# A change to a kernel

A Trainium2 kernel in Tile. Each change is traced through the code before it is run; then its result is given, and at the end why.

## The inputs

From the reference program:

~~~python
D_MODEL = 2048
BATCH = 1
SEQ = 128
DEPTH = 1
DEC_BATCH = 1
DEC_SEQ = 256
PAST_LEN = 128
GRID_W = 64
GLA_HEADS = 4
GLA_DK = 128
GLA_DV = 256
GLA_KEY_WIDTH = GLA_HEADS * GLA_DK
GLA_VAL_WIDTH = GLA_HEADS * GLA_DV
GLA_RANK = 16
GLA_TAU = 16.0
FOURIER_GROUPS = 4
FOURIER_GROUP_DIM = 256
FOURIER_WIDTH = FOURIER_GROUPS * FOURIER_GROUP_DIM
IN_COLS = 2 * GLA_KEY_WIDTH + 2 * GLA_VAL_WIDTH + 2 * GLA_RANK + FOURIER_WIDTH
FFN_HIDDEN = ((8 * D_MODEL + 3 * 256 - 1) // (3 * 256)) * 256
N_MOD = 6
EPS = 1e-6
kernel_name = "hybrid_gla_fnet_diffusion_step"
_drawn_inputs = setup_inputs
def setup_inputs(seed: int = 0) -> dict:
    key = jax.random.key(seed)
    ks = jax.random.split(key, 32)
    f32 = jnp.float32
    nrm = lambda i, shape, s: (jax.random.normal(ks[i], shape, f32) * s)
    gain = lambda i, shape: 1.0 + 0.05 * jax.random.normal(ks[i], shape, f32)
    st_shape = (DEC_BATCH, DEPTH, GLA_HEADS, GLA_DK, GLA_DV)
    return {
        'x_prompt': nrm(0, (BATCH, SEQ, D_MODEL), 1.0),
        'x_sample': nrm(1, (DEC_BATCH, DEC_SEQ, D_MODEL), 1.0),
        'state_gla_fwd': nrm(2, st_shape, 1.0),
        'state_gla_bwd': nrm(3, st_shape, 1.0),
        'c': nrm(4, (DEC_BATCH, D_MODEL), 1.0),
        'c_ctx': nrm(5, (D_MODEL,), 1.0),
        'w_ada': nrm(6, (DEPTH, D_MODEL, N_MOD * D_MODEL), D_MODEL ** -0.5),
        'b_ada': nrm(7, (DEPTH, N_MOD * D_MODEL), 0.02),
        'norm_pre_mix': gain(8, (DEPTH, D_MODEL)),
        'norm_post_mix': gain(9, (DEPTH, D_MODEL)),
        'norm_pre_ffn': gain(10, (DEPTH, D_MODEL)),
        'norm_post_ffn': gain(11, (DEPTH, D_MODEL)),
        'w_in': nrm(12, (DEPTH, D_MODEL, IN_COLS), D_MODEL ** -0.5),
        'w_a2_fwd': nrm(13, (DEPTH, GLA_RANK, GLA_KEY_WIDTH), GLA_RANK ** -0.5),
        'b_a_fwd': nrm(14, (DEPTH, GLA_KEY_WIDTH), 0.1),
        'w_a2_bwd': nrm(15, (DEPTH, GLA_RANK, GLA_KEY_WIDTH), GLA_RANK ** -0.5),
        'b_a_bwd': nrm(16, (DEPTH, GLA_KEY_WIDTH), 0.1),
        'gla_out_norm': gain(17, (DEPTH, GLA_HEADS, GLA_DV)),
        'w_br_gla': nrm(18, (DEPTH, GLA_VAL_WIDTH, D_MODEL), GLA_VAL_WIDTH ** -0.5),
        'w_br_four': nrm(19, (DEPTH, FOURIER_WIDTH, D_MODEL), FOURIER_WIDTH ** -0.5),
        'w_gate': nrm(20, (DEPTH, D_MODEL, 2 * D_MODEL), D_MODEL ** -0.5),
        'b_gate': nrm(21, (DEPTH, 2 * D_MODEL), 0.02),
        'w_out': nrm(22, (DEPTH, D_MODEL, D_MODEL), D_MODEL ** -0.5),
        'w_ffn_gate': nrm(23, (DEPTH, D_MODEL, FFN_HIDDEN), D_MODEL ** -0.5),
        'w_ffn_up': nrm(24, (DEPTH, D_MODEL, FFN_HIDDEN), D_MODEL ** -0.5),
        'w_ffn_down': nrm(25, (DEPTH, FFN_HIDDEN, D_MODEL), FFN_HIDDEN ** -0.5),
    }
def setup_inputs(seed=0):
    import zlib
    import numpy as np
    out = dict(_drawn_inputs(seed))
    spreads = {}
    factors = {'state_gla_fwd': 6.813, 'state_gla_bwd': 6.951, 'gla_out_norm': 3.031, 'b_gate': 8.0}
    for name, (base, spread) in spreads.items():
        noise = np.random.default_rng([zlib.crc32(name.encode()), seed]).standard_normal(out[name].shape)
        drawn = base * np.exp(spread * noise) if base else spread * noise
        out[name] = __import__('jax').numpy.asarray(drawn.astype(out[name].dtype))
    for name, factor in factors.items():
        out[name] = (out[name] * factor).astype(out[name].dtype)
    return out
~~~

## The kernel

This version passes the check below. Parts that the changes do not touch are left out, as marked.

~~~python
import math
from contextlib import ExitStack
import numpy as np
import concourse.bass as bass
import concourse.tile as tile
from concourse import mybir
from concourse._compat import with_exitstack
from concourse.masks import make_identity
F32 = mybir.dt.float32
F32R = mybir.dt.float32r
U32 = mybir.dt.uint32
U16 = mybir.dt.uint16
AF = mybir.ActivationFunctionType
ALU = mybir.AluOpType
PSUM = bass.MemoryType.PSUM
DRAM = bass.MemoryType.DRAM
ENG = mybir.EngineType
P = 128
D = 2048
KT = D // P
TC = 128
TL = 256
T = TC + TL
CH = 64
NH = 4
# ... lines 26 to 33 left out
G = 1024
# ... lines 35 to 42 left out
HC, HL = TC // 2 + 1, TL // 2 + 1
HT = HC + HL
HO = TC // 2 - 1 + TL // 2 - 1
C_CR = C_SEL3 + 96
D_CE, D_CS = 0, 129
D_CB = D_CS + 128
# ... lines 49 to 51 left out
D_SB = D_SA + HL
ND = D_SB + HC
NC = C_CR + ND
def _constants():
# ... lines 56 to 58 left out
    same = (j // CH) == (i // CH)
# ... lines 60 to 81 left out
    d[:, D_CS : D_CS + 128] = cs
# ... lines 83 to 89 left out
    d[:, D_TA + HC : D_TA + HT] = pt[TL][0][:P]
    d[0, D_TB + HC : D_TB + HT] = pt[TL][0][P]
    d[1 : 1 + HC, D_TB : D_TB + HC] = pt[TC][0][:HC]
    d[: HL - 2, D_SA : D_SA + HL] = pt[TL][1][1 : HL - 1]
    d[: HC - 2, D_SB : D_SB + HC] = pt[TC][1][1 : HC - 1]
    return c
@with_exitstack
def tile_step(ctx: ExitStack, tc: tile.TileContext, a, o):
    nc = tc.nc
    PE, ACT, DVE, POOL, SP = nc.tensor, nc.scalar, nc.vector, nc.gpsimd, nc.sync
    ctx.enter_context(nc.allow_non_contiguous_dma(reason="small column loads"))
    const = ctx.enter_context(tc.tile_pool(name="const", bufs=1))
    actp = ctx.enter_context(tc.tile_pool(name="actp", bufs=1))
    wp = ctx.enter_context(tc.tile_pool(name="wp", bufs=4))
    dram = ctx.enter_context(tc.tile_pool(name="dram", bufs=1, space=DRAM))
# ... lines 105 to 108 left out
    POOL.memset(eps_t, EPS)
    POOL.memset(ones, 1.0)
# ... lines 111 to 120 left out
    selr = const.tile([P, 64], F32, name="selr")
    tmp1 = const.tile([P, 1], F32, name="tmp1")
    ctx.enter_context(tc.manual_schedule(engines={ENG.PE, ENG.Activation, ENG.DVE, ENG.Pool}))
    segs = ((0, TC, 0), (TC, T, 1))
    def alloc_A():
        return tuple(actp.tile([P, KT, T], F32R, tag=f"A_{n}", name=f"A_{n}") for n in ("hi", "lo"))
    def alloc_r(t, name):
        return tuple(actp.tile([P, 8, T], F32R, tag=f"{t}_{n}", name=f"{name}_{n}") for n in ("hi", "lo"))
    def halves(t):
        tl = [actp.tile([P, 8, T], F32, tag=f"{t}_{n}", name=f"{t}{n}") for n in ("hi", "lo")]
        return lambda k: tl[k // 8][:, k % 8, :], tl
    def two(w, i):
        return [w[i, 0], w[i, 1]]
    srcs = [a["w_v"][k] for k in range(KT)]
    QK = (4, 5, 6, 7, 2, 3)
    GF, FO0 = 22, 24
    for i in QK:
        srcs += two(a["w_in"], i)
    kinds = {}
    for i in range(32):
        srcs += two(a["w_gate"], i)
        if i >= FO0:
            g, kh = divmod(i - FO0, 2)
            for n in range(2):
                kinds[len(srcs)] = f"p{n}"
# ... lines 146 to 152 stand in the diff
        mix_order.append(("a", i))
        if i % 2 == 0 and n_b < KT:
            mix_order.append(("b", n_b))
            n_b += 1
    for b, i in mix_order:
        if b == "o":
            srcs += two(a["w_in"], 8 + i)
        elif b == "b":
            kinds[len(srcs)] = "fold"
            srcs.append(a["w_br_four"][i])
        else:
            srcs.append(a["w_br_gla"][i])
    for i in range(KT):
        srcs += two(a["w_out"], i)
    HEAD = 3
    ffn_order = [(kind, 0, j) for j in range(FC) for kind in "gu"]
    def down_src(c, n, kh):
        return a["w_d"][c, 2 * n : 2 * n + 2, :, 512 * kh : 512 * kh + 512].rearrange("i p x -> p i x")
    first = [two(a["w_" + kind], j) for kind, _, j in ffn_order[:HEAD]]
    srcs += [f[g] for g in range(2) for f in first]
    for kind, _, j in ffn_order[HEAD:]:
        srcs += two(a["w_" + kind], j)
    srcs = iter(enumerate(srcs))
    raws, ready = [], []
    def load(raw=None):
        n, src = next(srcs, (0, None))
        if src is not None:
            kind = kinds.get(n)
            if kind == "p0":
                raw = fold_in[0].tile([P, G], F32, tag="rp0", name="rp0")
            elif raw is None:
                raw = wp.tile([P, G], F32, tag="raw", name="raw", bufs=2)
# ... lines 185 to 187 left out
    def fold(raw):
        ws = fold_in[0].tile([P, 2, 4, P], F32, tag="ws", name="ws")
        w = raw.rearrange("p (g i c) -> p i g c", g=4, i=2)
        DVE.tensor_add(ws[:, 0], w[:, 0], w[:, 1])
        DVE.tensor_sub(ws[:, 1], w[:, 1], w[:, 0])
        return ws.rearrange("p i g c -> p (i g c)")
    half_done = []
    def split(at=None, eng=DVE, hold=False, defer=None):
        if raws:
            raw, kind = raws.pop(0)
            if kind == "p0":
                first_of.append(raw)
                return
            if kind == "p1":
                r0 = first_of.pop()
                ws = fold_in[0].tile([P, G], F32, tag="ws", name="ws")
                DVE.tensor_add(ws, r0, raw)
                DVE.tensor_sub(r0, r0, raw)
                for x in (ws, r0):
# ... lines 207 to 217 left out
            def rest():
                ACT.copy(hi, raw)
# ... lines 220 to 229 left out
    def push(at=None, eng=DVE, hold=False):
# ... lines 231 to 238 left out
    def step(side):
        if side is not None:
            next(side, None)
    def gemm(dst, w, x, kts, n=P, n0=0, k0=0, first=True, last=True):
        for k in range(kts):
            for j, (wi, xi) in enumerate(((0, 0), (0, 1), (1, 0))):
# ... lines 245 to 248 left out
    def proj(pool, x, dst, side=None):
        p = pool.tile([P, T], F32, tag="mm", name="pmm")
        for g in range(2):
# ... lines 252 to 254 left out
            step(side)
    def paced(gen, rate):
        due = 0.0
        while True:
            due += rate[0]
            while due >= 1.0:
                due -= 1.0
                if next(gen, 1) is not None:
                    return
            yield
    def split_act(hi, lo, src):
        ACT.copy(hi, src)
        DVE.tensor_sub(lo, src, hi.bitcast(F32))
    def tok_sum(dst, *src):
        for t in range(3):
            for n, s in enumerate(src):
# ... lines 271 to 278 left out
        ACT.activation(dst, src, AF.Sqrt, bias=eps_t[:, 0:1], scale=scale)
        DVE.reciprocal(dst, dst)
    def rows(pool, dst, r, bufs=2):
# ... lines 282 to 284 left out
        PE.matmul(dst, ones, dg, start=True, stop=True)
    hf_d = dram.tile([P, KT, T], F32, name="hf_d")
    hT = alloc_A()
    psm = ctx.enter_context(tc.tile_pool(name="psm", bufs=3, space=PSUM))
    pss = ctx.enter_context(tc.tile_pool(name="pss", bufs=5, space=PSUM))
    with ExitStack() as s:
        pa = s.enter_context(tc.tile_pool(name="pa", bufs=1))
        spad = pa.tile([P, KT, 32], F32, name="spad")
        POOL.memset(spad, 0.0)
        pb = s.enter_context(tc.tile_pool(name="pb", bufs=2))
        slabs = {}
        def load_slab(kb):
            slabs[kb] = [pb.tile([P, KT // 2, 256], F32, tag="slab", name="slab", bufs=5) for _ in range(2)]
            for n, sl in enumerate(slabs[kb]):
# ... lines 299 to 304 left out
        def split_w(kb, defer):
# ... lines 306 to 308 left out
            if kb == 0:
                ACT.copy(hi, raw)
            split(defer=defer)
            if kb:
                ACT.copy(hi, raw)
            defer.append(lambda: DVE.tensor_sub(lo, raw, hi.bitcast(F32)))
            return take(), (hi, lo)
        xn, xnt = halves("C")
        for q in range(4):
            SP.dma_start(
                xnt[q // 2][:, 4 * (q % 2) : 4 * (q % 2) + 4, :], a["xT"][:, 4 * q : 4 * q + 4, :],
            )
        load_slab(0)
        SP.dma_start(cols, a["b_ada"])
        SP.dma_start(norms, a["norms"])
        cst = pa.tile([P, 2], F32, name="cstA")
        SP.dma_start(cst, a["consts"][:, C_SELS : C_SELS + 2])
        load_w(0)
        load_slab(1)
        load_w(1)
        wlr = pa.tile([P, KT, 32], F32, name="wlr")
        def load_later():
            SP.dma_start(wlr, a["w_lr"])
            SP.dma_start(coef[:, 0:2], a["consts"][:, C_COEF : C_COEF + 2])
            SP.dma_start(bgate, a["b_gate"])
            SP.dma_start(gnorm, a["gnorm"])
            SP.dma_start(selr, a["consts"][:, C_SELR : C_SELR + 64])
        def fold_h(kb):
            f, h = xn(kb), scr[:, kb % 8, :]
            for n, (e0, e1, c0, c1) in enumerate(((1, 128, TC + 1, T - 1), (HL + 1, HT - 1, 1, TC - 1))):
                m = e1 - e0
                up, down = h[:, c0 : c0 + m], h[:, c1 : c1 - m : -1]
                DVE.tensor_add(f[:, e0:e1], up, down)
                o0 = HT + n * (HL - 2)
                DVE.tensor_sub(f[:, o0 : o0 + m], up, down)
# ... lines 344 to 350 stand in the diff
        pgm = pss.tile([P, 512], F32, tag="side", name="pgm")
        pgv, pmod = pgm[:, 0:256], pgm[:, 256:264]
        px = pss.tile([P, T], F32, tag="side", name="px")
        def gemv(kb, ks=range(KT)):
            slab = slabs[kb]
            for k in ks:
                q = 32 * (k % 4)
                PE.matmul(
                    pgv[q : q + 32, :], spad[:, k, :], slab[k // (KT // 2)][:, k % (KT // 2), :],
                    start=k < 4, stop=k >= KT - 4,
                )
        def passes(w):
            return ((0, w[0]), (0, w[1]), (1, w[0]))
        def vprod(kb, w, parts, ts=range(3)):
            js = passes(w)
            tg = [(t, g) for t in ts for g in range(2)]
            if kb < KT - 1:
                order = [(j, t, g) for j in parts for t, g in tg]
            else:
                order = [(j, t, g) for t, g in tg for j in parts]
            for j, t, g in order:
                x_, w_ = js[j]
                PE.matmul(
                    pv[2 * t + g], hT[x_][:, kb, t * P : (t + 1) * P], w_[:, g * 512 : (g + 1) * 512],
                    start=kb == 0 and j == 0, stop=kb == KT - 1 and j == 2,
                )
        xacc = [pa.tile([P, T], F32, name=f"xacc{u}") for u in range(XU)]
        lracc = pa.tile([P, T], F32, name="lracc")
        def flush(acc, first, dst=None):
            if first:
                DVE.tensor_copy(acc, px)
            else:
                DVE.tensor_add(dst if dst is not None else acc, acc, px)
        def xprod(u, kb, w):
            def mm():
                for j, (x_, w_) in enumerate(passes(w)):
                    PE.matmul(px, w_[:, u * P : (u + 1) * P], hT[x_][:, kb, :], start=j == 0, stop=j == 2)
            return mm, lambda dst=None: flush(xacc[u], kb == 0, dst)
        def lrprod(kb):
            def mm():
                for q in range(4):
                    PE.matmul(
                        px[32 * q : 32 * q + 32, :], wlr[:, kb + q, :], scr[:, (kb + q) % 8, :], start=True, stop=True,
# ... lines 394 to 404 left out
        warm(px, spad, 11)
        for t in range(3):
            for n, q in enumerate(qs):
                PE.matmul(
                    px[:, t * P : t * P + 64], q[:, t * P : (t + 1) * P], ones[:, 0:64], start=n == 0, stop=n == 1,
                )
        gemv(0, range(KT // 2))
        DVE.tensor_scalar_mul(msx, px[:, 0:T:P], 1.0 / D)
# ... lines 413 to 418 left out
        ACT.copy(ev, pgv)
        for t in range(3):
            PE.matmul(px[:, t * P : (t + 1) * P], r0[:, t : t + 1].to_broadcast([P, P]), ident, start=True, stop=True)
        rstd = pa.tile([P, T], F32, name="rstdA")
        prev = None
        for kb in range(KT):
# ... lines 425 to 447 left out
            DVE.tensor_mul(xr, xn(kb), rstd if kb else px)
# ... lines 449 to 451 left out
            if kb:
                ev = pb.tile([P, 256], F32, tag="ev", name="ev")
                ACT.copy(ev, pgv)
# ... lines 455 to 485 left out
            else:
                ACT.copy(rstd, px)
# ... lines 488 to 503 left out
        qk = actp.tile([P, 8, T], F32, tag="C_hi", name="qk")
# ... lines 505 to 521 left out
    adap = ctx.enter_context(tc.tile_pool(name="adap", bufs=1))
    def ada_rest(todo):
        for m in todo:
            for half in range(2):
                acc = adap.tile([P, 2, 1024], F32, tag="adacc", name="adacc")
                for k in range(KT):
                    w = adap.tile([P, 1024], F32, tag="adaw", name="adaw", bufs=2)
# ... lines 529 to 538 left out
                pr = pss.tile([P, 256], F32, tag="side", name="pr")
# ... lines 540 to 546 left out
                ACT.copy(ev, pr)
                yield
                pt = pss.tile([P, 2, P], F32, tag="side", name="ptm")
# ... lines 550 to 555 left out
                bc = lambda v: v[:, 8 * half : 8 * half + 8].unsqueeze(2).to_broadcast([P, 8, 2])
# ... lines 557 to 564 left out
    rate = [1.0]
    ada_gen = ada_rest((2, 3, 4))
    ada = paced(ada_gen, rate)
    mid = ctx.enter_context(ExitStack())
    pk = mid.enter_context(tc.tile_pool(name="pk", bufs=1))
    wnr = pk.tile([P, 8, KT], F32, name="wnr")
    def gate_unit(i, side):
        def dst(p):
            g = pk.tile([P, T], F32, tag="gz", name="gz", bufs=2)
            ACT.activation(g, p, AF.Identity, bias=bgate[:, i : i + 1])
            SP.dma_start(gates_d[i], g)
        proj(psm, hT, dst, side)
    with ExitStack() as s:
        pg = s.enter_context(tc.tile_pool(name="pg", bufs=1))
        cg = actp.tile([P, 8 * T], F32R, tag="C_lo", name="cg")
        tri, a2, lr = cg[:, 0:512], cg[0:98, 768:1792], cg[0:98, 7 * T : 8 * T]
        part = pg.tile([P, 512], F32R, name="a2part")
        raw3 = [pg.tile([P, 768], F32, tag=t, name="raw3") for t in ("la", "lah", "lal")]
        SP.dma_start(raw3[0][:, 0:640], a["consts"][:, 0:640])
        SP.dma_start(raw3[0][:, 640:736], a["consts"][:, C_SEL3 : C_SEL3 + 96])
        for c in range(2):
            src = a["a2"][:, 512 * c : 512 * c + 512]
            for n in range(3):
                SP.dma_start(raw3[1 + c][32 * n : 32 * n + 32, 0:512], src[0:32])
            SP.dma_start(raw3[1 + c][96:98, 0:512], src[32:33].to_broadcast([2, 512]))
        mask = pg.tile([P, 2, CH], U32, name="mask")
        ss = pg.tile([P, 3, 4], F32, name="ss")
        def hf(c):
# ... lines 593 to 598 stand in the diff
                split_act(*out, src)
                return out
            def mm3(dst, w, x, first, last):
                for j, (wi, xi) in enumerate(((0, 0), (0, 1), (1, 0))):
                    PE.matmul(dst, w[wi], x[xi], start=first and j == 0, stop=last and j == 2)
            for h in range(NH):
                vh = [[v[:, t, h * DV : (h + 1) * DV] for v in vr] for t in range(3)]
                kr = pss.tile([P, 3, P], F32, tag="side", name="kr")
                for t in range(3):
                    PE.transpose(kr[:, t, :], kT[:, h, t * P : (t + 1) * P], ident)
                krs = pg.tile([P, 3, P], F32, tag="krs", name="krs")
# ... lines 610 to 615 stand in the diff
                    SP.dma_start(s0[d], a["s0"][d, h])
                if h == 0:
                    yield
                qin, kin, kcr, kout, dec = [], [], [], [], []
                z = [pss.tile([P, n, 2, P], F32, tag="side", name="z") for n in (2, 1)]
                for t in range(3):
                    PE.matmul(
                        z[t // 2][:, t % 2], lr[:, t * P : (t + 1) * P], a2[:, h * 2 * P : (h + 1) * 2 * P],
                        start=True, stop=True,
                    )
                yield
                la = pg.tile([P, 3, 2, P], F32, tag="la", name="la")
                lap = [la[:, 0:2], la[:, 2:3]]
                for n in range(2):
                    ACT.activation(lap[n], z[n], AF.Abs)
                ACT.activation(la, la, AF.Exp, scale=-1.0)
                ACT.activation(la, la, AF.Ln, bias=1.0)
                for n in range(2):
                    DVE.scalar_tensor_tensor(lap[n], z[n], 0.0, lap[n], op0=ALU.min, op1=ALU.subtract)
                lah, lal = (pg.tile([P, 3, 2, P], F32R, tag=t, name=t) for t in ("lah", "lal"))
                split_act(lah, lal, la)
                yield
                if h == 0:
                    yield
                    yield
                for d in range(2):
                    bT = pss.tile([P, T], F32, tag="side", name="bT")
                    for t in range(3):
                        for j, l in enumerate((lah, lal)):
# ... lines 645 to 648 left out
                    sx = pss.tile([P, 2, P], F32, tag="side", name="sx")
                    for j, l in enumerate((lah, lal)):
# ... lines 651 to 666 left out
                    DVE.tensor_mul(kc, chunks(ki)[:, :, d, :], tot.to_broadcast([P, 3, CH]))
# ... lines 668 to 670 left out
                    DVE.tensor_mul(dc, eb[:, e0 : e0 + 1], eb[:, e1 : e1 + 1])
                    qin.append(qi)
                    kin.append(ki)
                    kcr.append(kc)
                    kout.append(ko)
                    dec.append((tot, dc))
                    yield
                ats = []
                for d in range(2):
                    ats.append(pss.tile([P, 3, CH], F32, tag="side", name="at"))
                    for c in range(6):
                        cs = slice(c * CH, (c + 1) * CH)
                        PE.matmul(ats[d][hf(c), c // 2, :], kin[d][:, cs], qin[d][:, cs], start=True, stop=True)
                cr = pss.tile([P, 3, CH], F32, tag="side", name="cr")
                for t in range(3):
                    for d in range(2):
                        c = 2 * t + 1 - d
                        PE.matmul(
                            cr[hf(d), t, :], kcr[d][:, t, :], qin[d][:, c * CH : (c + 1) * CH], start=True, stop=True,
                        )
                for c in range(2):
                    DVE.copy_predicated(
                        att[hf(c), :, c * CH : (c + 1) * CH],
                        mask[hf(c), 0:1, :].to_broadcast([CH, 3, CH]), ats[0][hf(c)],
                    )
# ... lines 696 to 701 stand in the diff
                    DVE.tensor_add(v, v, am[hf(c)])
                for d in range(2):
                    ACT.copy(att[hf(d), :, (1 - d) * CH : (2 - d) * CH], cr[hf(d)])
                for d in range(2):
                    q2 = chunks(qin[d])[:, 1:3, 1 - d, :]
                    DVE.tensor_mul(q2, q2, dec[d][0][:, 1:3, :].to_broadcast([P, 2, CH]))
                yield
                kp = [split2((f"koh{d}", f"kol{d}"), kout[d]) for d in range(2)]
                apt = pg.tile([P, 2, 3, P], F32R, tag="la", name="ap")
                ap = [apt[:, 0], apt[:, 1]]
                split_act(*ap, att)
                yield
                qpt = [pg.tile([P, 2, 3, P], F32R, tag=t, name="qp") for t in ("lah", "lal")]
                qp = [[q[:, d] for q in qpt] for d in range(2)]
                for d in range(2):
                    split_act(*qp[d], qin[d].rearrange("p (t i) -> p t i", t=3))
                sp = [split2((f"s0h{d}", f"s0l{d}"), s0[d]) for d in range(2)]
                S = {}
                for d in range(2):
                    for n in range(2):
                        t = n * (1 + d)
                        dl = pss.tile([P, DV], F32, tag="side", name="dl")
                        mm3(dl, [k[:, n, :] for k in kp[d]], vh[t], True, True)
                        new = pg.tile([P, 1, DV], F32, tag=f"S{d}{n}", name="S")
                        if n == 0:
                            ACT.copy(new[:, 0, :], dl)
# ... lines 728 to 734 left out
                for t in range(3):
                    po = pss.tile([P, DV], F32, tag="side", name="po")
# ... lines 737 to 741 left out
                    ACT.copy(on(t, h), po.rearrange("p (a b) -> p a b", a=2))
# ... lines 743 to 748 left out
            for t in range(3):
                for h in range(NH):
                    z = on(t, h)
                    ACT.mul(z, z, rs[:, t, h : h + 1])
        def keep(t, i):
            return lambda p: ACT.copy(t[:, i, :], p)
        proj(psm, hT, keep(qk, QK[0]), ada)
        plr = pss.tile([P, T], F32, tag="side", name="plr")
        PE.matmul(plr[0:96, :], raw3[0][:, 640:736], qk[:, 7, :], start=True, stop=True)
        ACT.copy(lr[0:96], plr[0:96, :])
        DVE.tensor_sub(lr[64:96], plr[64:96, :], lr[64:96].bitcast(F32))
        POOL.memset(lr[96:98].bitcast(F32), 1.0)
        DVE.tensor_copy(tri, raw3[0][:, 0:512])
        DVE.tensor_copy(mask, raw3[0][:, C_MASK : C_MASK + 2 * CH].rearrange("p (a b) -> p a b", a=2))
        for c in range(2):
            dst = a2.rearrange("p (h d j) -> p d h j", d=2, j=P)[:, c]
            raw, up = (x.rearrange("p (h j) -> p h j", j=P) for x in (raw3[1 + c][0:98, 0:512], part[0:98]))
            ACT.copy(up, raw)
            DVE.tensor_scalar_mul(dst, up.bitcast(F32), coef[0:98, 1:2])
            DVE.scalar_tensor_tensor(dst, raw, coef[0:98, 0:1], dst.bitcast(F32), op0=ALU.mult, op1=ALU.add)
        gl = gla()
        def side():
            while True:
                next(gl, None)
                next(ada, None)
                yield
        sd = side()
        rate[0] = 1.0
# ... lines 777 to 785 stand in the diff
    four_d = dram.tile([KT, P, T], F32, name="four_d")
    with ExitStack() as s:
        pf_ = s.enter_context(tc.tile_pool(name="pdft", bufs=1))
        pw = 448
        cd = pf_.tile([P, ND], F32, name="cd")
        SP.dma_start(cd, a["consts"][:, C_CR:NC])
        d2 = pf_.tile([P, 2 * pw], F32R, name="d2")
        nyq = pf_.tile([P, 2, P], F32, name="nyq")
        POOL.memset(nyq, 0.0)
        bn = pf_.tile([P, HT], F32, name="bn")
        sx = s.enter_context(ExitStack())
        pxe = sx.enter_context(tc.tile_pool(name="pxe", bufs=1))
        fold_in.append(pxe)
        fx = actp.tile([P, 2, 4, T], F32, tag="C_lo", name="fx")
        def fetch(b):
            SP.dma_start(fx[:, b % 2], hf_d[:, 4 * b : 4 * b + 4, :])
        fetch(0)
        fetch(1)
        xe = pxe.tile([P, KT, 2, HT], F32R, name="xe")
        xo = alloc_r("B", "xo")
        wn4 = pxe.tile([P, G], F32, tag="ws", name="wn4")[:, 0 : 32 * KT].rearrange("p (k c) -> p k c", c=32)
        POOL.memset(wn4, 0.0)
        w01 = wnr.rearrange("p (g i) k -> p i k g", i=2)
        DVE.tensor_sub(wn4[:, :, 0:4], w01[:, 0], w01[:, 1])
        bnp = pss.tile([P, HT], F32, tag="side", name="bnp")
        def parts_of(b):
# ... lines 812 to 822 left out
        def folding():
            for b in range(4):
                parts_of(b)
                if b == 3:
                    ACT.copy(bn, bnp)
# ... lines 828 to 832 left out
                next(ada, None)
                yield
        sd = side()
        rate[0] = 0.5
        for i in range(GF, FO0):
            gate_unit(i, sd)
        cl = actp.tile([P, 6 * pw + HT], F32R, tag="C_lo", name="edT")
        pairs = [x[:, n * pw : n * pw + 2 * HT] for x, k in ((cl, 6), (d2, 2)) for n in range(k)]
        eT, dT = pairs[:4], pairs[4:]
        pnr = cl[:, 6 * pw :]
        fs = {}
        done = [0]
        def dft():
            def even(dst, stat):
                PE.matmul(dst, stat(0, P), cd[:, D_TA : D_TA + HT], start=True, stop=False)
                PE.matmul(dst, stat(1, HC + 1), cd[0 : HC + 1, D_TB : D_TB + HT], start=False, stop=True)
            def odd(dst, stat):
                for k, m, c0, o0, o1 in ((0, HL - 2, D_SA, HC, HT), (1, HC - 2, D_SB, 0, HC)):
                    PE.matmul(dst[:, o0:o1], stat(k, m), cd[0:m, c0 : c0 + o1 - o0], start=True, stop=True)
            for g in range(4):
                while done[0] < g + 1:
                    yield
                fe, fd = fs[g]
                xc = [pf_.tile([P, 2, 2, P], F32, tag=f"xc{m}", name="xc") for m in range(2)]
                px = pss.tile([P, 2, 129], F32, tag="side", name="px")
                cb = D_CB + 129 * g
# ... lines 859 to 870 stand in the diff
                for m, (x, part) in enumerate(((eT, even), (dT, odd))):
                    pp = pss.tile([P, HT], F32, tag="side", name="pp")
                    part(pp, lambda k, n: rot[m][0:n, k, off : off + P])
                    split_act(x[g][:, 0:HT], x[g][:, HT:], pp)
                yield
            pn = pss.tile([P, HT], F32, tag="side", name="pn")
            even(pn, lambda k, n: nyq[0:n, k, :])
            ACT.copy(pnr, pn)
            DVE.tensor_sub(pnr[64:96], pn[64:96], pnr[64:96].bitcast(F32))
            yield
        df = dft()
        def side():
            while True:
                next(df, None)
                next(ada, None)
# ... lines 886 to 891 stand in the diff
            if kh == 0:
                pfo = [psm.tile([P, 2 * n], F32, tag="mm", name="pfo") for n in (HT, HO)]
                fs[g] = [pf_.tile([P, n], F32, tag=f"fs{j}", name="fs") for j, n in enumerate((HT, HO))]
            for j, n in enumerate((HT, HO)):
                w, p = grab(), pfo[j]
                for k in range(8):
                    x = xo[kh][:, k, :] if j else xe[:, 8 * kh + k].rearrange("p a c -> p (a c)")
                    c = slice(k * P, (k + 1) * P)
                    PE.matmul(p, w[0][:, c], x[:, 0 : 2 * n], start=kh == k == 0, stop=False)
                    PE.matmul(p[:, 0:n], w[1][:, c], x[:, 0:n], start=False, stop=kh == 1 and k == 7)
                if kh:
# ... lines 903 to 910 stand in the diff
        fold_in.append(pc)
        wn = pc.tile([P, D], F32R, name="wn")
        oT = alloc_r("B", "o")
# ... lines 914 to 920 stand in the diff
                    SP.dma_start(
                        wr[g : g + 65 : 32, :].rearrange("p (i c) -> p i c", c=P),
                        src.rearrange("i p c -> p i c").to_broadcast([3, 8, P]),
                    )
                    if g % 2:
                        yield
                w = wn[:, n * h : n * h + n]
                ACT.copy(w, wr)
                DVE.tensor_sub(w[32:64], wr[32:64], w[32:64].bitcast(F32))
                yield
        nw = nyq_weights()
        gates, raw_gates = {}, []
        gorder = iter([u for u in mix_order if u[0] != "o"])
        def gate_of():
            u = next(gorder, None)
            if u is not None:
                b, i = u
                g = pc.tile([P, T], F32, tag="gate", name="gate", bufs=4)
                SP.dma_start(g, gates_d[i + (16 if b == "b" else 0)])
                y = None
                if b == "a":
                    y = pc.tile([P, T], F32, tag="yb", name="yb", bufs=4)
                    SP.dma_start(y, four_d[i])
                gates[u] = g, y
                raw_gates.append(g)
# ... lines 946 to 948 left out
        def gcol(p, i):
            pt = pss.tile([P, T], F32, tag="side", name="pt")
            for t in range(3):
                PE.transpose(pt[:, t * P : (t + 1) * P], on(t, i // 2)[:, i % 2, :], ident)
            g = pc.tile([P, T], F32, tag="gs", name="gs")
# ... lines 954 to 956 left out
        def four(i):
            w = grab(hold=True)
            d = pc.tile([P, 2, HT], F32, tag="fd", name="fd")
            y = pc.tile([P, T], F32, tag="yb", name="y", bufs=4)
            for m, x in enumerate((eT, dT)):
                pf = (pss if m else psm).tile([P, 512], F32, tag="side" if m else "mm", name="pf")
                for k in range(4):
                    c = slice(512 * m + k * P, 512 * m + (k + 1) * P)
                    PE.matmul(pf[:, 0 : 2 * HT], w[0][:, c], x[k], start=k == 0, stop=False)
                    PE.matmul(pf[:, 0:HT], w[1][:, c], x[k][:, 0:HT], start=False, stop=m == 1 and k == 3)
                if m == 0:
                    PE.matmul(pf[:, 0:HT], wn[0:96, i * P : (i + 1) * P], pnr[0:96], start=False, stop=True)
                ACT.copy(d[:, m], pf[:, HT : 2 * HT])
                DVE.tensor_add(d[:, m], d[:, m], pf[:, 0:HT])
            g, _ = gates.pop(("b", i))
            for lo, n, base in ((0, TC, 0), (TC, TL, HC)):
                h = n // 2
                DVE.tensor_add(y[:, lo : lo + h], d[:, 0, base : base + h], d[:, 1, base : base + h])
                DVE.tensor_sub(
                    y[:, lo + h : lo + n], d[:, 0, base + h : base : -1], d[:, 1, base + h : base : -1],
                )
            DVE.tensor_mul(y, y, g)
            SP.dma_start(four_d[i], y)
            settle()
        def side():
            while True:
                next(df, None)
                for _ in range(2):
                    next(nw, None)
                next(ada, None)
                yield
        sd = side()
# ... lines 989 to 999 stand in the diff
            if b == "b":
                four(i)
            else:
                if mT is None:
                    mT = alloc_A()
                p = psm.tile([P, T], F32, tag="mm", name="pmm")
                gemm(p, grab(hold=True), oT, 8)
                g, y = gates.pop((b, i))
                DVE.tensor_mul(g, g, p)
                DVE.tensor_add(y, y, g)
                settle()
                if late:
                    split_act(*late.pop())
                late.append((mT[0][:, i, :], mT[1][:, i, :], y))
                step(sd)
            gate_of()
        split_act(*late.pop())
    mid.close()
    mg32, _ = halves("B")
    x1, x1t = halves("C")
    with ExitStack() as s:
        pe = s.enter_context(tc.tile_pool(name="pe", bufs=2))
        hid_of = lambda: tuple(
            pe.tile([P, FC, T], F32R, tag=f"hid_{n}", name=f"hid_{n}", bufs=1) for n in ("hi", "lo")
        )
# ... lines 1025 to 1029 left out
                x1t[q // 2][:, 4 * (q % 2) : 4 * (q % 2) + 4, :], a["xT"][:, 4 * q : 4 * q + 4, :],
            )
        ACT.activation(tmp1, eps_t, AF.Sqrt)
        qs = [pd.tile([P, T], F32, tag=f"qs{n}", name="qs", bufs=1) for n in range(3)]
        def add_sq(total, src, first):
            sq = total if first else pd.tile([P, T], F32, tag="sq", name="sq")
            ACT.activation(sq, src, AF.Square)
            return None if first else sq
        def wout(p, i):
            sq0 = add_sq(qs[0], p, i == 0)
            for lo, hi, c in segs:
                ACT.mul(mg32(i)[:, lo:hi], p[:, lo:hi], mods[:, 2, i, c : c + 1])
            sq2 = add_sq(qs[2], mg32(i), i == 0)
            if i == 0:
                DVE.tensor_mul(qs[1], mg32(i), x1(i))
            else:
                DVE.tensor_add(qs[0], qs[0], sq0)
                pr = pd.tile([P, T], F32, tag="pr", name="pr")
                DVE.tensor_mul(pr, mg32(i), x1(i))
                DVE.tensor_add(qs[1], qs[1], pr)
                DVE.tensor_add(qs[2], qs[2], sq2)
        def wout_last(p, i):
            sq0, sq2 = (pd.tile([P, T], F32, tag="sq", name="sq") for _ in range(2))
            pr = pd.tile([P, T], F32, tag="pr", name="pr")
            ACT.activation(sq0, p, AF.Square)
            for lo, hi, c in segs:
# ... lines 1056 to 1062 stand in the diff
        for i in range(KT):
            p = psm.tile([P, T], F32, tag="mm", name="pmm")
            for g in range(2):
                n = 2 * i + g - 2 * KT
                if n < -6:
                    w = grab()
                else:
                    w = take()
                    if raw2 is None:
                        raw2 = adap.tile([P, 2, G], F32, tag="adacc", name="raw2")
                    if n <= -4:
                        load(raw2[:, n % 2, :])
                    if n <= -5:
                        load()
                    split()
                    if -4 <= n <= -2:
                        split(spare_h.get(n, spare_w))
                    if n >= -4:
                        load()
                    if n == -4:
                        load(raw2[:, 1, :])
                gemm(p, w, mT, 8, k0=8 * g, first=g == 0, last=g == 1)
                if g:
                    if i < KT - 1:
                        wout(p, i)
                    else:
                        last3 = wout_last(p, i)
                step(ada)
            if i == KT - 4:
                for _ in ada_gen:
                    pass
        E0, S0, S12 = (pss.tile([P, 2, 3, 64], F32, tag="side", name="pst") for _ in range(3))
        def wide_sum(dst, *src):
            for t in range(3):
                for n, x in enumerate(src):
# ... lines 1098 to 1102 left out
        prow, prow2 = (pss.tile([P, T], F32, tag="side", name="prow") for _ in range(2))
        def rows2(dst, n):
            for t in range(3):
                PE.matmul(
                    dst[:, t * P : (t + 1) * P], r[:, n, t : t + 1].to_broadcast([P, P]), ident, start=True, stop=True,
# ... lines 1108 to 1132 left out
        def res_a(k):
            (POOL if k else DVE).tensor_add(x1(k), t1s.pop(k), x1(k))
        hp.insert(0, pss.tile([P, T], F32, tag="side", name="pmm"))
# ... lines 1136 to 1145 left out
        zt = [pss.tile([P, T], F32, tag="side", name="z") for _ in range(2)]
# ... lines 1147 to 1150 left out
        def res_b(k):
# ... lines 1152 to 1160 left out
            else:
# ... lines 1162 to 1167 left out
                ACT.copy(h2[0][:, k, :], z)
# ... lines 1169 to 1179 left out
        for k in range(KT + 1):
# ... lines 1181 to 1197 left out
            if k in (9, 12):
                split(None, POOL)
# ... lines 1200 to 1206 left out
        slots = [t[:, n, :] for t, k in (
            (actp.tile([P, 3, G], F32, tag="C_hi", name="u012"), 3), (actp.tile([P, 3, G], F32, tag="C_lo", name="u345"), 3),
            (adap.tile([P, 2, G], F32, tag="adacc", name="u67"), 2),
        ) for n in range(k)]
# ... lines 1211 to 1236 left out
        def left_sums():
# ... lines 1238 to 1242 left out
            def parts(dst, src):
                return [lambda: ACT.copy(dst[0], src), lambda: sub(dst[1], src, f(dst[0]))]
# ... lines 1245 to 1283 left out
        for _, src in srcs:
# ... lines 1285 to 1308 left out
                    e[3] = wp.tile([P, G], F32, tag="raw", name="raw", bufs=2)
                else:
                    e[3] = pf.tile([P, G], F32, tag="raw", name="raw")
# ... lines 1312 to 1329 left out
        def split_next():
# ... lines 1331 to 1338 left out
            ACT.copy(hi, src)
# ... lines 1340 to 1367 left out
        def ada_last():
            m = 5
            acc, wt = (adap.tile([P, 2, 512], F32, tag="adaw", name=n, bufs=2) for n in ("acc5", "w5"))
            for q in range(4):
# ... lines 1372 to 1394 left out
                ACT.copy(ev, pr)
# ... lines 1396 to 1399 left out
                bc = lambda v: v[:, 4 * q : 4 * q + 4].unsqueeze(2).to_broadcast([P, 4, 2])
# ... lines 1401 to 1422 left out
        def products(w, todo, by_tile=False):
            order = [(x, y) for x in ((0, 1),) for y in todo] if by_tile else [((0,), y) for y in todo] + [((1,), y) for y in todo]
            for ws, (dst, stat, mov, first, last, *more) in order:
                for w_ in ws:
                    for m in range(2):
                        for x_ in range(2 - w_):
                            PE.matmul(
                                dst, stat[x_][m], mov(w[w_], m),
                                start=first and w_ == m == x_ == 0, stop=last and w_ == m == 1,
                                skip_group_check=any(more),
# ... lines 1433 to 1440 left out
        pgu = [pss.tile([P, 512], F32, tag="side", name="pgu") for _ in range(5)]
# ... lines 1442 to 1453 left out
        def evict(c, kind):
# ... lines 1455 to 1457 left out
            if kind == "A":
                now.extend([lambda: ACT.copy(sq, B["Q"]), lambda: ACT.copy(s1, B["X"])])
            elif kind == "B":
                now.append(lambda: ACT.copy(s5, B["Z"]))
            elif kind == "C":
                now.append(lambda: silu(g0, B["Q"]))
            elif kind == "E":
                now.append(lambda: ACT.copy(e2, B["X"]))
# ... lines 1466 to 1475 left out
        def turn_hid(dst, t, pool, tag):
# ... lines 1477 to 1481 left out
            pend.extend([lambda: ACT.copy(hi, pt), lambda: DVE.tensor_sub(lo, pt, hi.bitcast(F32))])
            return pt
        Q_DMA = ACT
        def apart(src, mid, dst):
            def op():
                ACT.copy(
# ... lines 1488 to 1491 left out
        def together(src, dst):
            return lambda: ACT.copy(
                dst.bitcast(U16).rearrange("p (x h) -> p h x", h=2), src.bitcast(U16).rearrange("p (h x) -> p h x", h=2),
            )
        def hid_parts(t, src):
            hi, lo = (x[:, :, t * P : (t + 1) * P] for x in hid)
            src = src.rearrange("p (j c) -> p j c", j=FC)
            return [lambda: ACT.copy(hi, src), lambda: DVE.tensor_sub(lo, src, hi.bitcast(F32))]
        def hid_sums(h1, h2):
            r, (hi, lo) = dt["raw"], dt["S"]
            add, sub = DVE.tensor_add, DVE.tensor_sub
            return [
                lambda: add(r[:, 0], h2[:, 0:2], h2[:, 2:4]), lambda: sub(r[:, 1], r[:, 0], h1[:, 0:2]),
                lambda: sub(r[:, 2], h1[:, 2:4], r[:, 1]), lambda: sub(r[:, 3], h1[:, 0:2], h2[:, 0:2]),
                lambda: ACT.copy(hi, r),
# ... lines 1507 to 1510 left out
        def Hd(t, kh):
            return [[x[:, 2 * kh + m, t * P : (t + 1) * P] for m in range(2)] for x in hid]
# ... lines 1513 to 1525 left out
        def to_sums(k, p, c):
            u = dt["out"][turn[0] % 4]
            turn[0] += 1
            ACT.copy(u, p)
            if c == 0:
                SP.dma_start(sums_d[k], u)
            else:
                POOL.dma_start(sums_d[k], u, accum_op=ALU.add)
            d_live[0] -= 1
        def sums_back():
            psums.append(actp.tile([P, 6, 512], F32, tag="B_hi", name="psums"))
            w = [adap.tile([P, 2, 512], F32, tag="adaw", name="back", bufs=2) for _ in range(2)]
            at = dict(q2=unit(0, 0), q3=unit(0, 1), p2=unit(1, 0), p3=unit(1, 1), p4=unit(2, 0), p5=unit(2, 1))
            at.update({k: w[n // 2][:, n % 2, :] for n, k in enumerate(("q1", "p1", "p6", "p7"))})
# ... lines 1540 to 1555 left out
        def add_last(t, n, p, done):
            DVE.tensor_add(unit(t, n), unit(t, n), p)
            ACT.activation(ep[0], unit(t, n), AF.Square, accum_out=ssq[:, t, done : done + 1])
# ... lines 1559 to 1561 left out
        rate[0] = 1.0
        ada = paced(ada_last(), rate)
        ada_at = (('B0', 'B2', 'E0', 'E2', 'F0', 'G1', 'G3', 'H0'), ('A2', 'B0', 'B2', 'E0', 'E2', 'F0', 'G3', 'H1'))
        pd_tiles, hid_last, x1b, done = None, None, None, 0
        d_bank, late_w = {}, []
        for kind, c, i in steps:
# ... lines 1568 to 1575 left out
            if last_c and done >= 2:
# ... lines 1577 to 1581 left out
            if kind == "D":
                w = grab2()
                n, kh = i // 2, i % 2
                if kh == 0:
                    while pend:
                        pend.pop(0)()
                    pool, tag = (pss, "side") if done % 2 or (c, n) == (NFC - 2, 3) else (psm, "mm")
# ... lines 1589 to 1592 left out
                todo = [
                    (pd_tiles[t], [[x[:, 2 * kh + m, t * P : (t + 1) * P] for m in range(2)] for x in h], mov_d, kh == 0, kh == 1)
# ... lines 1595 to 1597 left out
                if kh == 1:
# ... lines 1599 to 1604 left out
                    else:
                        for t in range(3):
                            pend.append(lambda t=t, n=n, p=pd_tiles[t], d=done: add_last(t, n, p, d))
                        if done == 1:
                            pend.append(lambda: DVE.tensor_add(r3, ssq[:, :, 0], ssq[:, :, 1]))
                        done += 1
# ... lines 1611 to 1632 left out
            else:
# ... lines 1634 to 1692 left out
                if (kind == "A" and i < 2) if turned[0] else c < LAST and kind + str(i) in ada_at[c > 1]:
                    step(ada)
# ... lines 1695 to 1702 left out
        bk = [pss.tile([P, 512], F32, tag="side", name="bk") for _ in range(5)]
# ... lines 1704 to 1706 left out
        def block(t, g, fill=()):
            n, kh = d_order[2 + g // 2], g % 2
            stat = [[x[:, 2 * kh + m, t * P : (t + 1) * P] for m in range(2)] for x in hid_last]
            products(late_w[g], [(bk[sums_at[t][g // 2]], stat, mov_d, kh == 0, kh == 1)])
            if kh:
# ... lines 1712 to 1736 left out
        def residual(t, n, on_act=False, later=False):
# ... lines 1738 to 1750 left out
            if on_act:
                POOL.tensor_add(x, x, tmp)
# ... lines 1753 to 1787 left out
def kernel(**inputs):
# ... lines 1789 to 1806 left out
    wi = x["w_in"][0]
# ... lines 1808 to 1812 left out
    d["w_in"] = _tiles(np.concatenate([wi[:, :1024], wi[:, 2048:3072], fo], 1))
# ... lines 1814 to 1839 left out
    for n, shape in (("yT", (P, KT, T)), ("s", (2, NH, DK, DV))):
# ... lines 1841 to 1851 left out
~~~

## The check

Each version is built for the chip and then run in the instruction-level simulator with its race detector on. The run must end, and the outputs must be finite and agree with the reference within bounds. A version can fail by a data race, a semaphore race, a deadlock, NaN or inf, wrong values, a read of memory that it has not written, or a refusal by the build. The simulator fills memory that was never written with NaN and refuses most reads of bytes that still belong to an earlier tile. Tile gives a tile its slot at its first write; tiles of one tag take their slots in the order in which the code first writes them, while other ready work may be reordered; a deadlock over slots is found when the kernel is built.

## Change 1, to the kernel above

~~~diff
--- before.py
+++ after.py
@@ -146,7 +146,7 @@
                 srcs.append(a["w_in"][16 + 2 * g + n, kh])
     mix_order, n_b = [], 0
     for i in range(8):
-        k = (0, 0, 1, 2, 2, 2, 1, 2)[i]
+        k = (0, 1, 1, 2, 1, 2, 1, 2)[i]
         mix_order += [("o", i)] + [("b", n_b + j) for j in range(k)]
         n_b += k
     for i in range(KT):
@@ -344,7 +344,7 @@
             ACT.copy(f[:, 0:HL:P], h[:, TC : TC + P + 1 : P])
             ACT.copy(f[:, HL : HT : HC - 1], h[:, 0:HC : HC - 1])
         def keep_h(q):
-            SP.dma_start(hf_d[:, 8 * q : 8 * q + 8, :], xnt[q])
+            (ACT if q else SP).dma_start(hf_d[:, 8 * q : 8 * q + 8, :], xnt[q])
         scr = actp.tile([P, 8, T], F32, tag="B_lo", name="scr")
         pv = [psm.tile([P, 512], F32, tag="mm", name="pv") for _ in range(3)]
         pv += [pss.tile([P, 512], F32, tag="side", name="pv") for _ in range(3)]
@@ -593,6 +593,9 @@
             return slice(64 * (c % 2), 64 * (c % 2) + 64)
         def chunks(x):
             return x.rearrange("p (t c i) -> p t c i", t=3, c=2)
+        def column(n):
+            src = a["w_in"][16 + n // 2, n % 2].rearrange("p (k c) -> p k c", c=P)[:, :, 0]
+            POOL.dma_start(wnr[:, n // 2, 8 * (n % 2) : 8 * (n % 2) + 8], src)
         def gla():
             def split2(tags, src):
                 out = [pg.tile([P, src.shape[1], src.shape[2]], F32R, tag=t, name="part") for t in tags]
@@ -610,6 +613,9 @@
                 ACT.copy(krs, kr)
                 att = pg.tile([P, 3, P], F32, tag="att", name="att")
                 POOL.memset(att, 0.0)
+                if h:
+                    column(4 * h - 2)
+                    column(4 * h - 1)
                 s0 = []
                 for d in range(2):
                     s0.append(pg.tile([P, 1, DV], F32, tag=f"s0{d}", name="s0"))
@@ -696,6 +702,11 @@
                 yield
                 am = pg.tile([P, 3, CH], F32, tag="am", name="am")
                 POOL.memset(am, 0.0)
+                column(4 * h)
+                column(4 * h + 1)
+                if h == NH - 1:
+                    column(14)
+                    column(15)
                 DVE.copy_predicated(am, mask[:, 1:2, :].to_broadcast([P, 3, CH]), ats[1])
                 for c in range(2):
                     v = att[hf(c), :, c * CH : (c + 1) * CH]
@@ -777,9 +788,6 @@
         for i in QK[1:]:
             proj(psm, hT, keep(qk, i), sd)
         for i in range(GF):
-            if i < 16:
-                src = a["w_in"][16 + i // 2, i % 2].rearrange("p (k c) -> p k c", c=P)[:, :, 0]
-                SP.dma_start(wnr[:, i // 2, 8 * (i % 2) : 8 * (i % 2) + 8], src)
             gate_unit(i, sd)
         for _ in gl:
             pass
@@ -859,12 +867,14 @@
                 for t, (p0, m) in enumerate(((0, P), (P, HC + 1))):
                     PE.matmul(px[0:m, t], fe[:, p0 : p0 + m], cd[:, D_CE : D_CE + 129], start=True, stop=False)
                     PE.matmul(px[0:m, t], bn[:, p0 : p0 + m], cd[:, cb : cb + 129], start=False, stop=True)
+                py = pss.tile([P, 2, P], F32, tag="side", name="py")
+                for t, (p0, m) in enumerate(((0, HL - 2), (HL - 2, HC - 2))):
+                    PE.matmul(py[0:m, t], fd[:, p0 : p0 + m], cd[:, D_CS : D_CS + P], start=True, stop=True)
+                for t, m in enumerate((P, HC + 1)):
                     ACT.copy(xc[0][0:m, t], px[0:m, t, 0:P].unsqueeze(1).to_broadcast([m, 2, P]))
                     ACT.copy(nyq[0:m, t, g : g + 65 : 32], px[0:m, t, P : P + 1].to_broadcast([m, 3]))
-                px = pss.tile([P, 2, P], F32, tag="side", name="px")
-                for t, (p0, m) in enumerate(((0, HL - 2), (HL - 2, HC - 2))):
-                    PE.matmul(px[0:m, t], fd[:, p0 : p0 + m], cd[:, D_CS : D_CS + P], start=True, stop=True)
-                    ACT.copy(xc[1][0:m, t], px[0:m, t].unsqueeze(1).to_broadcast([m, 2, P]))
+                for t, m in enumerate((HL - 2, HC - 2)):
+                    ACT.copy(xc[1][0:m, t], py[0:m, t].unsqueeze(1).to_broadcast([m, 2, P]))
                 yield
                 off = (P - 32 * g) % P
                 rot = [x.rearrange("p t r c -> p t (r c)") for x in xc]
@@ -886,6 +896,7 @@
                 yield
         sd = side()
         rate[0] = 1.0
+        more = paced(ada_gen, [0.5])
         for i in range(FO0, 32):
             gate_unit(i, sd)
             g, kh = divmod(i - FO0, 2)
@@ -903,8 +914,9 @@
                     f = fs[g][j]
                     ACT.copy(f, p[:, n : 2 * n])
                     DVE.tensor_add(f, f, p[:, 0:n])
-            if kh:
-                done[0] = g + 1
+                    if j:
+                        done[0] = g + 1
+                step(more)
         sx.close()
         fold_in.clear()
         pc = s.enter_context(tc.tile_pool(name="pc", bufs=1))
@@ -914,7 +926,7 @@
         def nyq_weights():
             n = D // 2
             for h in range(2):
-                wr = pc.tile([P, n], F32, tag="ws", name="wr")
+                wr = pc.tile([P, n], F32, tag="wr", name="wr")
                 POOL.memset(wr, 0.0)
                 for g in range(4):
                     src = a["w_br_four"][8 * h : 8 * h + 8, 32 * g : 32 * g + 1, (2 * g + 1) * P : (2 * g + 2) * P]
@@ -989,11 +1001,11 @@
         mT, late = None, []
         for b, i in mix_order:
             if b == "o":
-                rate[0] = 0.75
-                if i == 2:
+                rate[0] = 1.0 if i < 2 else 0.25
+                if i == 1:
                     gate_of()
                 proj(psm, hT, lambda p: gcol(p, i), sd)
-                if i == 2:
+                if i == 1:
                     gate_of()
                 rate[0] = 0.0
                 continue
@@ -1056,7 +1068,7 @@
                 ACT.mul(mg32(i)[:, lo:hi], p[:, lo:hi], mods[:, 2, i, c : c + 1])
             ACT.activation(sq2, mg32(i), AF.Square)
             return sq0, pr, sq2
-        rate[0] = 0.7
+        rate[0] = 0.77
         spare_h = {-4: ((pe, "hid_hi", 1), (pe, "hid_lo", 1)), -2: ((pe, "S0", 1), (pe, "S1", 1))}
         spare_w = ((adap, "adaw", 2), (adap, "adaw", 2))
         raw2 = None
~~~

### Trace

1. The hunks in diff order.
   - `mix_order`: the distribution `k` of b-units over o-units changes.
   - `keep_h(1)`: its DMA into `hf_d` moves to the ACT queue.
   - `column(n)`: new function, a POOL DMA into `wnr` (pool pk).
   - `gla`: calls to `column` after `POOL.memset(att, 0.0)` and after `POOL.memset(am, 0.0)`.
   - The SP loads of `wnr` in the gate loop are removed.
   - `dft`: the second `px` becomes `py` (tag "side", 5 banks), and the ACT copies follow all the matmuls.
   - `more = paced(ada_gen, [0.5])` is added, with `step(more)` in the `for j` loop, and `done[0]` is set under `if j`.
   - `wr` moves from tag "ws" to its own tag "wr" in pc.
   - The o-phase rates change, and the `gate_of` pair moves from i == 2 to i == 1.
   - The `wout` rate becomes 0.77.

2. Does `k` still give a consistent stream? Old (0,0,1,2,2,2,1,2) sums to 10; new (0,1,1,2,1,2,1,2) sums to 10. The order is o0, o1, b0, o2, b1, o3, b2, b3, o4, b4, o5, b5, b6, o6, b7, o7, b8, b9, then the old tail. `srcs` and the consuming loop both walk `mix_order`, so each weight meets its user.

3. Is everything `four(0)` reads written after only o0 and o1? `proj` calls `step(side)` inside `for g in range(2)`, so each unit gives two side steps.
   - df: gates 24 and 25 find `done[0]` = 0. Gate 26 runs both parts of g = 0, and gate 27 waits. Gate 28 runs g = 1, and gate 30 runs g = 2. Gate 31 waits, then `done[0]` = 4. o0 runs the two parts of g = 3, and o1's first step writes `pnr`. Three steps are needed and four are available.
   - nw: each h has three yields, so six `next` calls finish both halves of `wn`. With two per side step that is three steps, again by o1's first.
   `four(0)` is emitted after o1, so `eT`, `dT`, `pnr` and `wn` are all written earlier in program order, with one step to spare.

4. Could a "fold" raw be split while `fold_in` is empty or still holds pxe? Between the last FO unit and b0 stand four chunks (o0 and o1, two each), where there were six. Raw tiles have `bufs=2` and the wp pool has `bufs=4`. The body of `push` and the rest of `split` are left out. `fold_in.append(pc)` precedes the o loop.

5. Gates: `g` must be loaded before `DVE.tensor_mul(y, y, g)`. The old shape was gate_of, proj(o2), gate_of, b0, o3, b1. The new one is gate_of, proj(o1), gate_of, b0, o2, b1. Relative to b0 the calls are the same, so whatever `gcol` or `settle` does (lines left out) falls between the same pairs. Two units are outstanding against `bufs=4`. For a-units `four_d[i]` is fetched two units ahead: a0 reads `four_d[0]`, written by b0 long before, and the later tail is unchanged.

6. `keep_h(1)` on ACT: ACT issues HWDGE DMAs legally. The source `xnt[1]` is written by DVE and ACT instructions emitted earlier, so ACT waits only on earlier work and no cycle forms. The readers are `fetch(b)` on SP. The Trainium skill's DMA page says that for a DMA that reads what an earlier DMA wrote, a shared queue is not a substitute for the completion wait, and that only the full completion semaphore means the data has landed. `hf_d` is a tracked DRAM tile, so the dependency of `fetch` on both stores carries that wait, as does the reuse of "C_lo" by `cg`.

7. `column` coverage: h = 0 gives 0, 1. h = 1 gives 2, 3 and 4, 5. h = 2 gives 6, 7 and 8, 9. h = 3 gives 10, 11, then 12, 13, 14, 15. That is 0 to 15, each once. Source and destination expressions equal the removed ones with n for i. All are emitted before `for _ in gl: pass` ends, and the readers of `wnr` (`w01`) come later.

8. Is the POOL DMA legal? It has no cast and no transpose, and goes from DRAM to SBUF, [P, 8] 4-byte elements. A 512-byte source step gives about 1024 descriptors per side. The skill's hang page warns of too many descriptors for the 16 KiB per partition Pool carveout. Sixteen partitions of 16 KiB at 16 bytes hold 16384 for each ring, and at most four of these DMAs stand together: about 4096. The neighbouring `POOL.memset(am, 0.0)` writes other bytes, so nothing needs ordering there.

9. `dft` with `px` and `py` live together: two of five "side" banks. Among the other users in that stretch are `pr`/`ptm` of ada and `pp`; the printed readers of `pr` and `pp` follow them closely. PE writes px t = 0 (m = 128) and t = 1 (m = 66), then py with m = 127 and 63. ACT then copies the same ranges: `(P, HC + 1)` and `(HL - 2, HC - 2)`. The second `start=True` in a bank clears bits and leaves data, and each first group is complete, so late reading returns the same values. Both tiles' copies precede the yield, so slot reuse has its releases in program order.

10. `done[0] = g + 1` under `if kh` and `if j` follows the copy and add of `fs[g][1]`. With j = 1 last, all of `fs[g]` is written. `step(more)` at j = 0 advances only ada, not df, so no early reader appears.

11. Two `paced` wrappers share `ada_gen`. They are called at separate times, never nested, and exhaustion returns 1, which ends the wrapper. ada steps before `wout`: formerly 12 in the o-phase; now 8 from `more`, 4 for o0 and o1, and 3 for the rest, 15 in all. So `mods[:, 2]` is not later than before when `wout(p, 0)` reads it. The full drain at i == KT - 4 still precedes `raw2` on tag "adacc" (first at i = 13).

12. Space: "wr" adds 4096 bytes to pc. Printed pc tiles: wn 8192, ws 4096, wr 4096, gate 6144, yb 6144, fd 1552, gs 1536, total 31760. pxe occupied the same region before: xe 16·2·194·4 = 24832, rp0 4096, ws 4096, total 33024. The new pc lies about 1,250 bytes below a region that already fitted, though lines 954–956 could hold another tile. The whole SBUF total cannot be formed. The separate tag also removes a slot wait between fold and `nyq_weights`.

13. Weighing: no fault was followed to its end. The riskiest access is `four(0)` reading `pnr` and `wn` one unit earlier. It is closed by `step(side)` running twice per `proj`, giving four steps against three needed. What remains is unseen space in pc and the unseen split look-ahead. The forecast is that the version should pass.

Verdict before the run: it passes the check (chance of passing: 85 in 100).

### Result

The version passed the check. It also gave the right result on a Trainium2 chip.

## Why change 1 passed

A near version deadlocked:

~~~text
DeadlockException: Deadlock detected!
Tile Chi_7639 (needed by I-7653, InstDMACopy from kernel.py::1041) is waiting for a slot of tag 'C_hi' of pool 'actp' (bufs=1); all of that tag's slots are held by qk_1394.
Tile Clo_7640 (needed by I-7655, InstDMACopy from kernel.py::1041) is waiting for a slot of tag 'C_lo' of pool 'actp' (bufs=1); all of that tag's slots are held by edT_4558.
Tile ws_5734 (needed by I-5735, InstTensorTensor from kernel.py::191) is waiting for a slot of tag 'ws' (without tag= or offset=, a tile's tag is its name) of pool 'pc' (bufs=1); all of that tag's slots are held by wr_5720.
[cut]
~~~

From that version to this one:

~~~diff
--- before.py
+++ after.py
@@ -927,5 +927,5 @@
             n = D // 2
             for h in range(2):
-                wr = pc.tile([P, n], F32, tag="ws", name="wr")
+                wr = pc.tile([P, n], F32, tag="wr", name="wr")
                 POOL.memset(wr, 0.0)
                 for g in range(4):
~~~

In `fold`, each b-unit's weight is written to a pc tile of tag "ws". For each half, `nyq_weights` fills `wr` over two generator steps (the memset and two loads, then two more loads) and reads it with `ACT.copy(w, wr)` and `DVE.tensor_sub` only in the third. Two `next(nw, None)` run per side step. The first half of `wr` is therefore open after o0's first step and closed in its second. The second half is open after o0's second step and closed in o1's first. With b0 now after o1 instead of o2, its fold is emitted earlier, likely inside one of those windows; the look-ahead lines are left out.

`wr = pc.tile([P, n], F32, tag="wr", name="wr")` makes that harmless, because the two tiles no longer share a slot.

The near version has `tag="ws"` there. Its message says `ws_5734`, needed by I-5735, an InstTensorTensor, waits for the only slot, held by `wr_5720`. By the line marks, kernel.py::191 is the `DVE.tensor_add` of `fold`, its first write of `ws`. The holder's remaining reads were emitted later, the `DVE.tensor_sub` on the same DVE queue under `manual_schedule`, so the slot could not be freed. The waits on 'C_hi' and 'C_lo' come from later code and are likely consequences. The kernel before the change shared the tag safely with three o-units before b0; likely that later fold fell after both windows.

The trace in hindsight. The forecast was right, but the real risk was only partly reached. Step 12 decides it: "The separate tag also removes a slot wait between fold and `nyq_weights`". The message shows a build deadlock rather than a mere wait, and the trace never placed the fold against the life of `wr`. Step 3 had the needed count: six `next` calls, three side steps.

Step 4 noted four chunks instead of six but asked only about `fold_in`; it rests on the left-out split code. Step 8's "at most four of these DMAs stand together" is not shown by the code: h = 3 alone issues six, and no printed line drains the earlier ones. The result settles the space doubt and the Pool descriptor doubt for this kernel. The recounts 33024 and 15 hold.

To carry over. When the order of units that drive a generator changes, check for each bufs=1 tag shared between the generator and its driver whether a new tile is first written while the generator's tile still awaits a read emitted later.
